# Two-layer bidirectional gated delta-rule and short-convolution trunk with gated MLP

A Trainium2 kernel in Tile, and a series of changes to it. Each change is traced through the code, then its result is given.

Each of the two layers projects a 1040-column hidden state `x`, scaled by the norm weights (the `rstd` factor is applied at evacuation), with `dense`, where weights and activations are split into high and low F32R parts and every chunk accumulates three products per k tile in one PSUM bank. Query, key and value rows feed a chunked delta-rule scan in two directions, with the triangular inverses of the 128-column chunks kept in `Pd`; gate rows and short-convolution rows are parked in DRAM tiles `szd` and `yd`. The matmuls of those parked rows and of the second half of `w_out` get a deferred priority through `mmp[0]`, so that they can fill gaps around the scan. A gated MLP in four groups follows, and the last group of the last layer also applies the final norm and stores the output. Pools with fixed slots per tag hold the SBUF and PSUM tiles, and tracked reads, writes and tile releases order the engines.

## The inputs

The reference program's inputs, by name, type and shape:

~~~text
x: float32 [1, 1024, 1024]
meta_tokens: float32 [16, 1024]
norm1_w: float32 [2, 1024]
w_in: float32 [2, 1024, 3600]
conv_qkv_w: float32 [2, 3, 1536]
a_log: float32 [2, 2, 4]
dt_bias: float32 [2, 2, 4]
dn_norm_w: float32 [2, 128]
sc_conv_w: float32 [2, 3, 512]
w_out: float32 [2, 1024, 1024]
norm2_w: float32 [2, 1024]
w_gate_up: float32 [2, 1024, 5632]
w_down: float32 [2, 2816, 1024]
final_norm_w: float32 [1024]
~~~

## The kernel

This version passes the check below.

~~~python
from contextlib import ExitStack
import concourse.bass as bass
import concourse.tile as tile
from concourse import mybir
from concourse._compat import with_exitstack
F32 = mybir.dt.float32
F32R = mybir.dt.float32r
BF16 = mybir.dt.bfloat16
AF = mybir.ActivationFunctionType
ALU = mybir.AluOpType
DEPTH = 2
D = 1024
KT = 8
NMETA = 16
L = 1040
H = 4
HD = 128
FT = 22
EPS = 1e-6
NEG = -1e30
C_ID, C_UT, C_LT, C_NF, C_NB, C_SEL, C_SEL2, C_MISC = 0, 128, 256, 384, 512, 640, 704, 720
C_W = 724
P_L = 65
P_N1, P_N2, P_CV, P_SC, P_DN = 0, 8, 16, 52, 64
P_W = 2 * P_L + 8
FULL = [(0, 348), (348, 694), (694, 1040)]
TAIL = [(16, 528), (528, 1040)]
FIN = [(16, 528), (528, 784), (784, 1040)]
GROUPS = [list(range(0, 6)), list(range(6, 12)), list(range(12, 17)), list(range(17, 22))]
@with_exitstack
def trunk(ctx: ExitStack, tc: tile.TileContext, xT, w_in, w_ba, w_out, w_gu, w_dn,
          par_d, alog_d, dtb_d, cst_d, eye_d, out):
    nc = tc.nc
    sb = ctx.enter_context(tc.tile_pool(name="sb", bufs=1))
    wp = ctx.enter_context(tc.tile_pool(name="wp", bufs=3))
    dram = ctx.enter_context(tc.tile_pool(name="dram", bufs=1, space=bass.MemoryType.DRAM))
    psp = ctx.enter_context(tc.tile_pool(name="psp", bufs=2, space=bass.MemoryType.PSUM))
    cnt = [0]
    def nm(p):
        cnt[0] += 1
        return f"{p}_{cnt[0]}"
    def big(tag, dt=F32):
        return sb.tile([128, 4, L], dt, tag=tag, name=nm(tag))
    def row(tag, dt=F32, bufs=1):
        return sb.tile([128, L], dt, tag=tag, bufs=bufs, name=nm(tag))
    def t2k(tag):
        return sb.tile([128, 4, 128], F32, tag="ck2", bufs=5, name=nm(tag))
    def c4k(tag="c"):
        return sb.tile([128, L], F32, tag="c", bufs=2, name=nm(tag))
    def bank(tag):
        return psp.tile([128, 512], F32, tag=tag, name=nm("p" + tag))
    def pa():
        return bank("a")
    turn = [0]
    def pacc():
        return bank("acc")
    def pwide():
        turn[0] += 1
        return bank(("acc", "f")[turn[0] % 2])
    def pfirst():
        turn[0] += 1
        return bank(("acc", "a")[turn[0] % 2])
    def at_prio(p):
        tc.cur_priority = p
    mm = nc.tensor.matmul
    act = nc.scalar.activation
    tt = nc.vector.tensor_tensor
    stt = nc.vector.scalar_tensor_tensor
    ts = nc.vector.tensor_scalar
    ptt = nc.gpsimd.tensor_tensor
    dma = nc.sync.dma_start
    ident = sb.tile([128, 128], F32, name="ident")
    utri = sb.tile([128, 128], F32, name="utri")
    ltri = sb.tile([128, 128], F32, name="ltri")
    sel = sb.tile([128, 8, 8], F32, name="sel")
    sel2 = sb.tile([32, 16], F32, name="sel2")
    misc = sb.tile([128, 4], F32, name="misc")
    par = sb.tile([128, P_W], F32, name="par")
    dma(par, par_d)
    dma(ident, cst_d[:, C_ID:C_ID + 128])
    dma(utri, cst_d[:, C_UT:C_UT + 128])
    dma(ltri, cst_d[:, C_LT:C_LT + 128])
    dma(sel.rearrange("p a b -> p (a b)"), cst_d[:, C_SEL:C_SEL + 64])
    dma(sel2, cst_d[0:32, C_SEL2:C_SEL2 + 16])
    dma(misc, cst_d[:, C_MISC:C_MISC + 4])
    mask16, l2scale, l2bias = misc[:, 0:1], misc[0:8, 1:2], misc[0:8, 2:3]
    ones = sb.tile([128, 128], F32, name="ones")
    nc.vector.memset(ones, 1.0)
    epsc = sb.tile([128, 1], F32, name="epsc")
    nc.vector.memset(epsc, EPS)
    onec = sb.tile([128, 1], F32, name="onec")
    nc.vector.memset(onec, 1.0)
    identb = sb.tile([128, 128], BF16, name="identb")
    negm = [sb.tile([128, 128], BF16, name="negf"), sb.tile([128, 128], BF16, name="negb")]
    ctmp = c4k()
    dma(ctmp[:, 0:256], cst_d[:, C_NF:C_NF + 256])
    nc.vector.tensor_copy(identb, ident)
    nc.vector.tensor_copy(negm[0], ctmp[:, 0:128])
    nc.vector.tensor_copy(negm[1], ctmp[:, 128:256])
    alog = sb.tile([128, 2, 8], F32, name="alog")
    dtb = sb.tile([128, 2, 8], F32, name="dtb")
    dma(alog, alog_d.partition_broadcast(128))
    dma(dtb, dtb_d.partition_broadcast(128))
    def wsplit(src, hi, lo):
        kk = src.shape[1]
        raw = wp.tile([128, 4, 128], F32, tag="raw", bufs=2, name=nm("raw"))
        dma(raw[:, 0:kk, :], src)
        act(out=hi, in_=raw[:, 0:kk, :], func=AF.Copy)
        ptt(out=lo, in0=raw[:, 0:kk, :], in1=hi.bitcast(F32), op=ALU.subtract)
    def wload(src, nk):
        res = []
        for k0 in range(0, nk, 4):
            kk = min(4, nk - k0)
            hi = wp.tile([128, 4, 128], F32R, tag="whi", name=nm("whi"))
            lo = wp.tile([128, 4, 128], F32R, tag="wlo", name=nm("wlo"))
            wsplit(src[:, k0:k0 + kk, :], hi[:, 0:kk, :], lo[:, 0:kk, :])
            for k in range(kk):
                res.append((hi[:, k, :], lo[:, k, :]))
        return res
    mmp = [None]
    def dense(ws, xs, chunks, evac, pool=None):
        for (n0, n1) in chunks:
            n = n1 - n0
            ps = (pool or pacc)()
            K = len(xs)
            here = tc.cur_priority
            if mmp[0] is not None:
                at_prio(mmp[0])
            for k in range(K):
                (wh, wl), (xh, xl) = ws[k], xs[k]
                mm(ps[:, :n], wh, xh[:, n0:n1], start=(k == 0), stop=False)
                mm(ps[:, :n], wh, xl[:, n0:n1], start=False, stop=False)
                mm(ps[:, :n], wl, xh[:, n0:n1], start=False, stop=(k == K - 1))
            if mmp[0] is not None:
                mmp[0] = tc.cur_priority
                at_prio(here)
            evac(ps[:, :n], n0, n1)
    def split_scaled(h, wcol, xh, xl):
        act(out=xh, in_=h, func=AF.Copy, scale=wcol)
        stt(out=xl, in0=h, scalar=wcol, in1=xh.bitcast(F32), op0=ALU.mult, op1=ALU.subtract)
    def add_sq(h, ss, first):
        if first:
            act(out=ss, in_=h, func=AF.Square)
        else:
            sq = c4k("sq")[:, 0:h.shape[1]]
            act(out=sq, in_=h, func=AF.Square)
            tt(out=ss, in0=ss, in1=sq, op=ALU.add)
    def finish_rstd(ss, chunks):
        for (n0, n1) in chunks:
            n = n1 - n0
            ps = pa()
            mm(ps[:, :n], ones, ss[:, n0:n1], start=True, stop=True)
            act(out=ss[:, n0:n1], in_=ps[:, :n], func=AF.Sqrt, scale=1.0 / D, bias=epsc)
            nc.vector.reciprocal(out=ss[:, n0:n1], in_=ss[:, n0:n1])
    S = [(("a0", "a1", "a2"), "a3"), (("b0", "b1", "b2"), "b3")]
    def new_x(tags):
        (t0, t1, t2), r = tags
        A, B, C = big(t0, F32R), big(t1, F32R), big(t2, F32R)
        R = [row(r, F32R, 3) for _ in range(3)] + [row(r + "f", F32R)]
        return [(A[:, k, :], B[:, k, :]) for k in range(4)] + [(C[:, k, :], R[k]) for k in range(4)]
    x = new_x(S[0])
    h0 = [big(S[1][0][0]), big(S[1][0][1])]
    ss = row("rstd")
    hv = [h0[m // 4][:, m % 4, :] for m in range(KT)]
    pre = {i: wload(w_in[0, i], KT) for i in range(1)}
    for m in range(KT):
        dma(hv[m], xT[m])
        split_scaled(hv[m], par[:, P_N1 + m:P_N1 + m + 1], *x[m])
    for m in range(KT):
        add_sq(hv[m], ss, m == 0)
    finish_rstd(ss, FULL)
    hsrc = xT
    for l in range(DEPTH):
        last = l == DEPTH - 1
        X, Y = S[l % 2], S[1 - l % 2]
        pcol = lambda c: par[:, l * P_L + c:l * P_L + c + 1]
        rstd = ss
        base = tc.cur_priority
        def inproj(i, evac, pool=None):
            ws = pre.pop(i) if i in pre else wload(w_in[l, i], KT)
            dense(ws, x, FULL, evac, pool)
        def to_row(t):
            def f(ps, n0, n1):
                tt(out=t[:, n0:n1], in0=ps, in1=rstd[:, n0:n1], op=ALU.mult)
            return f
        def trow():
            return row(Y[1], F32, 3)
        def conv(src, dst, wc):
            act(out=dst, in_=src, func=AF.Copy, scale=pcol(wc + 1))
            stt(out=dst[:, 1:L], in0=src[:, 0:L - 1], scalar=pcol(wc), in1=dst[:, 1:L], op0=ALU.mult, op1=ALU.add)
            stt(out=dst[:, 0:L - 1], in0=src[:, 1:L], scalar=pcol(wc + 2), in1=dst[:, 0:L - 1], op0=ALU.mult, op1=ALU.add)
        szd = dram.tile([4, 128, L], F32, name=nm("szd"))
        yd = dram.tile([4, 128, L], F32, name=nm("yd"))
        vkd = dram.tile([9, 128, 2, 512], F32, name=nm("vkd"))
        aqd = dram.tile([9, 2, 128, 2, 512], F32, name=nm("aqd"))
        rnd = dram.tile([8, L], F32, name=nm("rnd"))
        od = dram.tile([9, 128, 512], F32, name=nm("od"))
        hd = dram.tile([KT, 128, L], F32, name=nm("hd"))
        m0d = dram.tile([2, 2, 4, 16, 16], F32, name=nm("m0d"))
        kq = {"q": big(Y[0][1]), "k": big(Y[0][0])}
        QT, KTt = kq["q"], kq["k"]
        l2 = [bank("f"), bank("f"), bank("b")]
        for i in range(8):
            t = trow()
            inproj(i, to_row(t), pfirst if l == 0 and i < 2 else None)
            dst = (QT if i < 4 else KTt)[:, i % 4, :]
            conv(t, dst, P_CV + 3 * i)
            act(out=dst, in_=dst, func=AF.Silu)
            sq = c4k("sq")
            act(out=sq, in_=dst, func=AF.Square)
            for j, (n0, n1) in enumerate(FULL):
                mm(l2[j][0:8, :n1 - n0], sel[:, i, :], sq[:, n0:n1], start=(i == 0), stop=(i == 7), skip_group_check=True)
        r8 = c4k("r8")[0:8]
        for j, (n0, n1) in enumerate(FULL):
            act(out=r8[:, n0:n1], in_=l2[j][0:8, :n1 - n0], func=AF.Sqrt, scale=l2scale, bias=l2bias)
        nc.vector.reciprocal(out=r8, in_=r8)
        dma(rnd, r8)
        for i in range(4):
            t = trow()
            inproj(8 + i, to_row(t))
            v = trow()
            conv(t, v, P_CV + 3 * (8 + i))
            act(out=v, in_=v, func=AF.Silu)
            for c0 in (1, 5):
                ps = pa()
                for c in range(4):
                    s0 = 16 + 128 * (c0 - 1 + c)
                    nc.tensor.transpose(ps[:, c * 128:(c + 1) * 128], v[:, s0:s0 + 128], ident)
                vt = t2k("vt")
                if c0 == 1:
                    act(out=vt.rearrange("p a b -> p (a b)"), in_=ps, func=AF.Copy)
                else:
                    nc.vector.tensor_copy(vt.rearrange("p a b -> p (a b)"), ps)
                dma(vkd[c0:c0 + 4, :, 0, i * 128:(i + 1) * 128].rearrange("c p e -> p c e"), vt)
            ps = pa()
            nc.tensor.transpose(ps[0:16, 0:128], v[:, 0:16], ident)
            vt = t2k("vt")
            nc.vector.tensor_copy(vt[0:16, 0, :], ps[0:16, 0:128])
            dma(vkd[0, 0:16, 0, i * 128:(i + 1) * 128], vt[0:16, 0, :])
        for i in range(8):
            bc = c4k("bc")
            dma(bc, rnd[i].partition_broadcast(128))
            dst = (QT if i < 4 else KTt)[:, i % 4, :]
            tt(out=dst, in0=dst, in1=bc, op=ALU.mult)
        wr = wp.tile([128, 4, 128], F32, tag="raw", bufs=2, name=nm("war"))[:, 0, :].rearrange("p (k m) -> p k m", k=8)
        wb = wp.tile([128, 4, 128], F32R, tag="whi", name=nm("wba"))[:, 0:2, :].rearrange("p a (b m) -> p (a b) m", m=32)
        dma(wr, w_ba[l])
        act(out=wb[:, :, 0:16], in_=wr, func=AF.Copy)
        tt(out=wb[:, :, 16:32], in0=wr, in1=wb[:, :, 0:16].bitcast(F32), op=ALU.subtract)
        bat = c4k("bat")
        for (n0, n1) in FULL:
            ps = pacc()
            for k in range(KT):
                for j in range(2):
                    mm(ps[0:32, :n1 - n0], wb[:, k, :], x[k][j][:, n0:n1], start=(k == 0 and j == 0), stop=(k == 7 and j == 1))
            tt(out=bat[0:32, n0:n1], in0=ps[0:32, :n1 - n0], in1=rstd[0:32, n0:n1], op=ALU.mult)
        ps = pa()
        for c in range(9):
            s0 = 0 if c == 0 else 16 + 128 * (c - 1)
            mm(ps[:, c * 16:(c + 1) * 16], bat[0:32, s0:s0 + 128], sel2, start=True, stop=True)
        def small(n):
            return sb.tile([128, 2, 9, 4], F32, tag=n, name=nm(n))
        def fl(t):
            return t.rearrange("p a b c -> p (a b c)")
        beta, g, negG, negE, gl, bkd = (small(n) for n in ("beta", "g", "negG", "negE", "gl", "bkd"))
        scr = c4k("scr")
        sv = [scr[:, 72 * i:72 * i + 72] for i in range(8)]
        psv = ps[:, 0:144].rearrange("p (c q e) -> p c q e", c=9, q=2)
        for d in range(2):
            nc.vector.tensor_copy(beta[:, d], psv[:, :, 0, 4 * d:4 * d + 4])
            tt(out=sv[0][:, 36 * d:36 * d + 36].rearrange("p (c h) -> p c h", c=9), in0=psv[:, :, 1, 4 * d:4 * d + 4],
               in1=dtb[:, l, 4 * d:4 * d + 4].unsqueeze(1).to_broadcast([128, 9, 4]), op=ALU.add)
        act(out=fl(beta), in_=fl(beta), func=AF.Exp, scale=-1.0)
        ts(out=fl(beta), in0=fl(beta), scalar1=1.0, scalar2=None, op0=ALU.add)
        nc.vector.reciprocal(out=fl(beta), in_=fl(beta))
        act(out=sv[1], in_=sv[0], func=AF.Abs)
        act(out=sv[1], in_=sv[1], func=AF.Exp, scale=-1.0)
        ts(out=sv[2], in0=sv[1], scalar1=2.0, scalar2=None, op0=ALU.add)
        nc.vector.reciprocal(out=sv[2], in_=sv[2])
        tt(out=sv[1], in0=sv[1], in1=sv[2], op=ALU.mult)
        tt(out=sv[2], in0=sv[1], in1=sv[1], op=ALU.mult)
        ts(out=sv[3], in0=sv[2], scalar1=1.0 / 17.0, scalar2=None, op0=ALU.mult)
        for q in (15, 13, 11, 9, 7, 5, 3):
            stt(out=sv[3], in0=sv[3], scalar=1.0 / q, in1=sv[2], op0=ALU.add, op1=ALU.mult)
        stt(out=sv[3], in0=sv[3], scalar=1.0, in1=sv[1], op0=ALU.add, op1=ALU.mult)
        ts(out=sv[0], in0=sv[0], scalar1=0.0, scalar2=None, op0=ALU.max)
        stt(out=sv[0], in0=sv[3], scalar=2.0, in1=sv[0], op0=ALU.mult, op1=ALU.add)
        nA = scr[:, 600:608]
        act(out=nA, in_=alog[:, l, :], func=AF.Exp)
        ts(out=nA, in0=nA, scalar1=-1.0, scalar2=None, op0=ALU.mult)
        for d in range(2):
            tt(out=g[:, d], in0=sv[0][:, 36 * d:36 * d + 36].rearrange("p (c h) -> p c h", c=9),
               in1=nA[:, 4 * d:4 * d + 4].unsqueeze(1).to_broadcast([128, 9, 4]), op=ALU.mult)
            ts(out=g[:, d, 0, :], in0=g[:, d, 0, :], scalar1=mask16, scalar2=None, op0=ALU.mult)
        psG = pa()
        for d in range(2):
            mm(psG[:, 36 * d:36 * d + 36], (utri, ltri)[d], fl(g)[:, 36 * d:36 * d + 36], start=True, stop=True)
        mm(psG[:, 72:144], ones, fl(g), start=True, stop=True)
        ts(out=fl(negG), in0=psG[:, 0:72], scalar1=-1.0, scalar2=None, op0=ALU.mult)
        act(out=fl(negE), in_=psG[:, 0:72], func=AF.Exp)
        ts(out=fl(negE), in0=fl(negE), scalar1=-1.0, scalar2=None, op0=ALU.mult)
        tt(out=fl(bkd), in0=psG[:, 72:144], in1=fl(negG), op=ALU.add)
        act(out=fl(bkd), in_=fl(bkd), func=AF.Exp)
        tt(out=fl(bkd), in0=fl(bkd), in1=fl(beta), op=ALU.mult)
        act(out=fl(gl), in_=psG[:, 72:144], func=AF.Exp)
        mmp[0] = base + 1000000
        def z_tile(m):
            t = trow()
            inproj(12 + m, to_row(t))
            act(out=t, in_=t, func=AF.Silu)
            nc.gpsimd.tensor_scalar(out=t, in0=t, scalar1=pcol(P_DN), scalar2=1.0, op0=ALU.mult, op1=ALU.mult)
            dma(szd[m], t)
        for i in range(4):
            t0 = trow()
            inproj(16 + 3 * i, to_row(t0))
            t1 = trow()
            inproj(17 + 3 * i, to_row(t1))
            ptt(out=t0, in0=t0, in1=t1, op=ALU.mult)
            t2 = trow()
            conv(t0, t2, P_SC + 3 * i)
            t1 = trow()
            inproj(18 + 3 * i, to_row(t1))
            ptt(out=t2, in0=t2, in1=t1, op=ALU.mult)
            dma(yd[i], t2)
            z_tile(i)
        mmp[0] = None
        Pd = [sb.tile([128, 4 * L], F32, tag=f"P{d}", name=nm("P")) for d in range(2)]
        Pv = [p[:, 0:4096].rearrange("p (q i) -> p q i", i=128) for p in Pd]
        at0 = [sb.tile([16, 4, 16], F32, tag=f"at0{d}", name=nm("at0")) for d in range(2)]
        P0 = [sb.tile([16, 4, 16], F32, tag=f"P0{d}", name=nm("P0")) for d in range(2)]
        qd0 = sb.tile([128, 4, 16], F32, tag="qd0", name=nm("qd0"))
        dirs0 = [0] if last else [0, 1]
        mts = sb.tile([128, 4 * L], F32, tag=Y[0][2], name=nm("mt"))[0:4, 0:1536].rearrange("p (d w a b) -> p d w a b", d=2, w=3, a=16)
        for c in range(9):
            n = 16 if c == 0 else 128
            s0 = 0 if c == 0 else 16 + 128 * (c - 1)
            ps = pa()
            for h in range(H):
                nc.tensor.transpose(ps[0:n, h * 128:(h + 1) * 128], KTt[:, h, s0:s0 + n], ident)
            kt = t2k("kt")
            act(out=kt[0:n].rearrange("p a b -> p (a b)"), in_=ps[0:n], func=AF.Copy)
            dma(vkd[c, 0:n, 1, :], kt[0:n].rearrange("p a b -> p (a b)"))
            kqp = [bank("f"), bank("f")]
            for h in range(H):
                o = (h % 2) * 256
                mm(kqp[h // 2][0:n, o:o + n], KTt[:, h, s0:s0 + n], KTt[:, h, s0:s0 + n], start=True, stop=True)
                mm(kqp[h // 2][0:n, o + 128:o + 128 + n], KTt[:, h, s0:s0 + n], QT[:, h, s0:s0 + n], start=True, stop=True)
            for d in (dirs0 if c == 0 else (0, 1)):
                tri = (utri, ltri)[d]
                gr = bank("b").rearrange("p (h i) -> p h i", h=4)
                for h in range(H):
                    mm(gr[:, h, 0:n], g[0:n, d, c, h:h + 1].to_broadcast([n, 128]), tri[0:n, 0:n], start=(h == 0), stop=True, skip_group_check=True)
                aq = c4k("aq")
                at = aq[:, 0:512].rearrange("p (h i) -> p h i", h=4)
                qd = aq[:, 512:1024].rearrange("p (h i) -> p h i", h=4)
                if c > 0 or d == 1:
                    eg = t2k("eg")
                    act(out=eg[:, :, 0:n], in_=gr[:, :, 0:n], func=AF.Exp)
                    tt(out=qd0 if c == 0 else qd, in0=QT[:, :, s0:s0 + n], in1=eg[:, :, 0:n], op=ALU.mult)
                mm(gr[0:n, :, 0:n], identb[0:n, 0:n], negm[d][0:n, 0:n].unsqueeze(1).to_broadcast([n, 4, n]), start=False, stop=True, skip_group_check=True)
                dt_ = t2k("dt")
                for h in range(H):
                    act(out=dt_[0:n, h, 0:n], in_=gr[0:n, h, 0:n], func=AF.Exp, bias=negG[0:n, d, c, h:h + 1])
                for j in range(2):
                    qk = kqp[j].rearrange("p (a b i) -> p a b i", a=2, b=2)[0:n, :, 1, 0:n]
                    o_ = at0[d][:, 2 * j:2 * j + 2, :] if c == 0 else at[:, 2 * j:2 * j + 2, :]
                    tt(out=o_, in0=qk, in1=dt_[0:n, 2 * j:2 * j + 2, 0:n], op=ALU.mult)
                for h in range(H):
                    o = (h % 2) * 256
                    dst = P0[d][:, h, :] if c == 0 else Pv[d][:, (c - 1) * 4 + h, :]
                    stt(out=dst, in0=kqp[h // 2][0:n, o:o + n], scalar=beta[0:n, d, c, h:h + 1], in1=dt_[0:n, h, 0:n], op0=ALU.mult, op1=ALU.mult)
                if c > 0:
                    dma(aqd[c, d].rearrange("p a b -> p (a b)"), aq[:, 0:1024])
                else:
                    Wm, Zm, Tm = (mts[:, d, w] for w in range(3))
                    dma(m0d[d, 0].rearrange("h j i -> j h i"), P0[d])
                    dma(Wm, m0d[d, 0])
                    dma(Zm, eye_d[0:4, :, :][:, 0:16, 0:16])
                    for s in (range(15, 0, -1) if d == 0 else range(0, 15)):
                        r0, r1, a0, a1 = (0, s, s, 16) if d == 0 else (s + 1, 16, 0, s + 1)
                        sh = [4, r1 - r0, a1 - a0]
                        ptt(out=Tm[:, r0:r1, a0:a1], in0=Wm[:, r0:r1, s:s + 1].to_broadcast(sh), in1=Zm[:, s:s + 1, a0:a1].to_broadcast(sh), op=ALU.mult)
                        ptt(out=Zm[:, r0:r1, a0:a1], in0=Zm[:, r0:r1, a0:a1], in1=Tm[:, r0:r1, a0:a1], op=ALU.subtract)
                    dma(m0d[d, 1], Zm)
                    dma(P0[d], m0d[d, 1].rearrange("h j i -> j h i"))
        Z0 = P0
        top = tc.cur_priority
        for d in range(2):
            if d == 1:
                at_prio(top + 100000)
            itt = (tt, ptt)[d]
            tmp = big(Y[0][2 - d])
            W = tmp[:, 0, 0:1024].rearrange("p (a b) -> p a b", a=32)
            Tm = tmp[:, 1, 0:1024].rearrange("p (a b) -> p a b", a=32)
            Xi = tmp[:, 2, 0:1024].rearrange("p (a b) -> p a b", a=32)
            XB = tmp[:, 3, 0:1024].rearrange("p (q c) -> p q c", q=32)
            P_ = Pv[d]
            B = [slice(32 * b, 32 * b + 32) for b in range(4)]
            dma(Xi, eye_d)
            for b in range(4):
                nc.vector.transpose(out=W[B[b]], in_=P_[B[b], :, B[b]].rearrange("p q i -> p i q"))
            for j in (range(0, 31) if d == 0 else range(31, 0, -1)):
                i0, i1, a0, a1 = (j + 1, 32, 0, j + 1) if d == 0 else (0, j, j, 32)
                sh = [128, i1 - i0, a1 - a0]
                itt(out=Tm[:, i0:i1, a0:a1], in0=W[:, i0:i1, j:j + 1].to_broadcast(sh), in1=Xi[:, j:j + 1, a0:a1].to_broadcast(sh), op=ALU.mult)
                itt(out=Xi[:, i0:i1, a0:a1], in0=Xi[:, i0:i1, a0:a1], in1=Tm[:, i0:i1, a0:a1], op=ALU.subtract)
            for b in range(4):
                nc.vector.transpose(out=P_[B[b], :, B[b]].rearrange("p q i -> p i q"), in_=Xi[B[b]])
                nc.vector.transpose(out=XB[B[b]].rearrange("p q c -> p c q"), in_=Xi[B[b]].rearrange("p i c -> p c i"))
            pairs = [(0, 1), (2, 3)] if d == 0 else [(3, 2), (1, 0)]
            QS = tmp[:, 2, 0:1024].rearrange("p (q c) -> p q c", q=32)
            X64 = tmp[:, 0:2, :].rearrange("p a b -> p (a b)")[:, 0:2048].rearrange("p (q c) -> p q c", q=32)
            for pi, (f, s) in enumerate(pairs):
                for qh in range(2):
                    qs = slice(16 * qh, 16 * qh + 16)
                    ps = pa().rearrange("p (q c) -> p q c", c=32)
                    for q in range(16):
                        mm(ps[B[s], q, :], P_[B[f], 16 * qh + q, B[s]], XB[B[f], 16 * qh + q, :], start=True, stop=True)
                    act(out=QS[B[s], qs, :], in_=ps[B[s]], func=AF.Copy, scale=-1.0)
                    ps = pa().rearrange("p (q c) -> p q c", c=32)
                    for q in range(16):
                        mm(ps[B[f], q, :], QS[B[s], 16 * qh + q, :], P_[B[s], 16 * qh + q, B[s]], start=True, stop=True)
                    act(out=P_[B[f], qs, B[s]], in_=ps[B[f]], func=AF.Copy)
                    if pi == 0:
                        ps = pa().rearrange("p (q c) -> p q c", c=32)
                        for q in range(16):
                            mm(ps[B[s], q, :], P_[B[s], 16 * qh + q, B[s]], QS[B[s], 16 * qh + q, :], start=True, stop=True)
                        fo, so = 32 * (f % 2), 32 * (s % 2)
                        act(out=X64[B[s], qs, fo:fo + 32], in_=ps[B[s]], func=AF.Copy)
                        nc.gpsimd.tensor_copy(X64[B[f], qs, fo:fo + 32], XB[B[f], qs, :])
                        nc.gpsimd.tensor_copy(X64[B[s], qs, so:so + 32], XB[B[s], qs, :])
                        nc.gpsimd.memset(X64[B[f], qs, so:so + 32], 0.0)
            F_, S_ = (slice(0, 64), slice(64, 128)) if d == 0 else (slice(64, 128), slice(0, 64))
            for qh in range(4):
                qs = slice(8 * qh, 8 * qh + 8)
                ps = pa().rearrange("p (q c) -> p q c", c=64)
                for q in range(8):
                    mm(ps[S_, q, :], P_[F_, 8 * qh + q, S_], X64[F_, 8 * qh + q, :], start=True, stop=True)
                act(out=X64[S_, qs, :], in_=ps[S_], func=AF.Copy, scale=-1.0)
                ps = pa().rearrange("p (q c) -> p q c", c=64)
                for q in range(8):
                    mm(ps[F_, q, :], X64[S_, 8 * qh + q, :], P_[S_, 8 * qh + q, S_], start=True, stop=True)
                act(out=P_[F_, qs, S_], in_=ps[F_], func=AF.Copy)
        at_prio(top + 50000)
        rec = sb.tile([128, 4 * L], F32, tag=Y[0][2], name=nm("rec"))
        O = big(Y[0][1])
        St = [t2k("S") for _ in range(2)]
        vvs = [c4k("vv") for _ in range(2)]
        bk = [[bank("f"), bank("f")], [bank("b"), bank("b")]]
        fin = row(Y[1] + "f")
        nfin = [0]
        done = set()
        def v4(t, p=128):
            return t[0:p].rearrange("p (h e) -> p h e", h=4)
        def scan_step(d, c, first, final):
            n = 16 if c == 0 else 128
            s0 = 0 if c == 0 else 16 + 128 * (c - 1)
            base = d * 2048
            V, K, A, Qd = (rec[:, base + 512 * i:base + 512 * i + 512].rearrange("p (h e) -> p h e", h=4) for i in range(4))
            dma(V[0:n].rearrange("p h e -> p (h e)"), vkd[c, 0:n, 0, :])
            if not final:
                dma(K[0:n].rearrange("p h e -> p (h e)"), vkd[c, 0:n, 1, :])
            if c > 0:
                dma(A.rearrange("p h e -> p (h e)"), aqd[c, d, :, 0, :])
                if not first:
                    dma(Qd.rearrange("p h e -> p (h e)"), aqd[c, d, :, 1, :])
                Zs = [Pv[d][:, (c - 1) * 4 + h, :] for h in range(4)]
                As = [A[:, h, :] for h in range(4)]
                Qs = [Qd[:, h, :] for h in range(4)]
            else:
                Zs = [Z0[d][:, h, :] for h in range(4)]
                As = [at0[d][:, h, :] for h in range(4)]
                Qs = [qd0[:, h, :] for h in range(4)]
            b0, b1 = (v4(t) for t in bk[d])
            vv = vvs[d]
            vn, vs = v4(vv[:, 0:512]), v4(vv[:, 512:1024])
            if first:
                r = V
            else:
                ks = b0
                for h in range(H):
                    mm(ks[0:n, h, :], KTt[:, h, s0:s0 + n], St[d][:, h, :], start=True, stop=True)
                r = vn
                for h in range(H):
                    stt(out=r[0:n, h, :], in0=ks[0:n, h, :], scalar=negE[0:n, d, c, h:h + 1], in1=V[0:n, h, :], op0=ALU.mult, op1=ALU.add)
            vr = b1
            for h in range(H):
                mm(vr[0:n, h, :], Zs[h], r[0:n, h, :], start=True, stop=True)
            need_o = not (c == 0 and d == 0)
            for h in range(H):
                if not final:
                    act(out=vs[0:n, h, :], in_=vr[0:n, h, :], func=AF.Copy, scale=bkd[0:n, d, c, h:h + 1])
            if need_o:
                for h in range(H):
                    act(out=vn[0:n, h, :], in_=vr[0:n, h, :], func=AF.Copy, scale=beta[0:n, d, c, h:h + 1])
            if not final:
                su = b0
                for h in range(H):
                    mm(su[:, h, :], K[0:n, h, :], vs[0:n, h, :], start=True, stop=True)
            extra = None
            if c == 0 and d == 1:
                vr2 = b0
                for h in range(H):
                    mm(vr2[0:n, h, :], Z0[0][:, h, :], V[0:n, h, :], start=True, stop=True)
                extra = v4(vv[:, 512:1024])
                for h in range(H):
                    act(out=extra[0:n, h, :], in_=vr2[0:n, h, :], func=AF.Copy, scale=beta[0:n, 0, 0, h:h + 1])
            if need_o:
                po = b1
                for h in range(H):
                    if not first:
                        mm(po[0:n, h, :], Qs[h], St[d][:, h, :], start=True, stop=False, skip_group_check=True)
                    mm(po[0:n, h, :], As[h], vn[0:n, h, :], start=first, stop=extra is None, skip_group_check=True)
                    if extra is not None:
                        mm(po[0:n, h, :], at0[0][:, h, :], extra[0:n, h, :], start=False, stop=True, skip_group_check=True)
            if not final:
                for h in range(H):
                    if first:
                        nc.vector.tensor_copy(St[d][:, h, :], su[:, h, :])
                    else:
                        stt(out=St[d][:, h, :], in0=St[d][:, h, :], scalar=gl[:, d, c, h:h + 1], in1=su[:, h, :], op0=ALU.mult, op1=ALU.add)
            if need_o:
                pof = po[0:n].rearrange("p h e -> p (h e)")
                if c > 0 and c not in done:
                    done.add(c)
                    o = t2k("o")
                    act(out=o.rearrange("p h e -> p (h e)"), in_=pof, func=AF.Copy)
                    dma(od[c], o.rearrange("p h e -> p (h e)"))
                else:
                    finalize(c, n, s0, po, pof)
        def finalize(c, n, s0, po, pof):
            ob = fin[:, 512 * (nfin[0] % 2):512 * (nfin[0] % 2) + 512]
            nfin[0] += 1
            o = ob[0:n].rearrange("p (h e) -> p h e", h=4)
            sz = O[:, :, s0:s0 + n]
            dma(sz, szd[:, :, s0:s0 + n].rearrange("m p t -> p m t"))
            if c > 0:
                dma(ob[0:n], od[c])
                tt(out=ob[0:n], in0=pof, in1=ob[0:n], op=ALU.add)
            else:
                nc.vector.tensor_copy(ob[0:n], pof)
            pt = v4(pa())
            st = sb.tile([128, 4], F32, tag="st", bufs=2, name=nm("st"))
            for h in range(H):
                act(out=pt[0:n, h, :], in_=o[:, h, :], func=AF.Square, accum_out=st[0:n, h:h + 1])
            act(out=st[0:n], in_=st[0:n], func=AF.Sqrt, scale=1.0 / HD, bias=epsc[0:n])
            nc.vector.reciprocal(out=st[0:n], in_=st[0:n])
            tt(out=o, in0=o, in1=st[0:n].unsqueeze(2).to_broadcast([n, 4, 128]), op=ALU.mult)
            for h in range(H):
                nc.tensor.transpose(pt[:, h, 0:n], o[:, h, :], ident[0:n, 0:n])
            tt(out=sz, in0=pt[:, :, 0:n], in1=sz, op=ALU.mult)
        for s in range(9):
            scan_step(0, s, s == 0, s == 8)
            if s < 8 or not last:
                scan_step(1, 8 - s, s == 0, s == (7 if last else 8))
        mmp[0] = base + 2000000
        chunks = TAIL if last else FULL
        hb = [big(X[0][0]), big(X[0][1])]
        hr = [hb[m // 4][:, m % 4, :] for m in range(KT)]
        t0 = 16 if last else 0
        yh = big(X[0][2], F32R)
        ys = []
        for i in range(4):
            t = trow()
            dma(t, yd[i])
            yl = row(X[1], F32R, 3) if i < 3 else row(X[1] + "f", F32R)
            act(out=yh[:, i, :], in_=t, func=AF.Copy)
            ptt(out=yl, in0=t, in1=yh[:, i, :].bitcast(F32), op=ALU.subtract)
            ys.append((yh[:, i, :], yl))
        def add_h(m):
            def f(ps, n0, n1):
                tt(out=hr[m][:, n0:n1], in0=ps, in1=hr[m][:, n0:n1], op=ALU.add)
            return f
        for m in range(KT):
            dma(hr[m][:, t0:L], hsrc[m][:, t0:L])
            dense(wload(w_out[l, m, :, 4:8, :], 4), ys, chunks, add_h(m))
        mmp[0] = None
        oh, ol = (sb.tile([128, 4, L], F32R, tag=f"P{d}", name=nm("o")) for d in range(2))
        for (n0, n1) in chunks[1:] + chunks[:1]:
            for h in range(H):
                act(out=oh[:, h, n0:n1], in_=O[:, h, n0:n1], func=AF.Copy)
                tt(out=ol[:, h, n0:n1], in0=O[:, h, n0:n1], in1=oh[:, h, n0:n1].bitcast(F32), op=ALU.subtract)
        os_ = [(oh[:, h, :], ol[:, h, :]) for h in range(H)]
        at_prio(base + 3000000)
        x2 = new_x(Y)
        ss = row("rstd")
        for m in range(KT):
            dense(wload(w_out[l, m, :, 0:4, :], 4), os_, chunks, add_h(m), pwide)
            cut = lambda t: t[:, t0:L]
            split_scaled(cut(hr[m]), pcol(P_N2 + m), cut(x2[m][0]), cut(x2[m][1]))
            add_sq(cut(hr[m]), cut(ss), m == 0)
        finish_rstd(ss, chunks)
        rstd2 = ss
        ah, al = (sb.tile([128, 4, L], F32R, tag=f"P{d}", name=nm("a")) for d in range(2))
        ax = big(X[0][2], F32R)
        slots = [(ah[:, i, :], al[:, i, :]) for i in range(4)] + [(ax[:, i, :], ax[:, 2 + i, :]) for i in range(2)]
        def frow():
            return row(X[1], F32, 3)
        for gi, grp in enumerate(GROUPS):
            for fi, f in enumerate(grp):
                t = frow()
                def ev_g(ps, n0, n1):
                    tt(out=t[:, n0:n1], in0=ps, in1=rstd2[:, n0:n1], op=ALU.mult)
                dense(wload(w_gu[l, f, 0], KT), x2, chunks, ev_g, pwide)
                act(out=t[:, t0:L], in_=t[:, t0:L], func=AF.Silu)
                ptt(out=t[:, t0:L], in0=t[:, t0:L], in1=rstd2[:, t0:L], op=ALU.mult)
                u = frow()
                def ev_u(ps, n0, n1):
                    tt(out=u[:, n0:n1], in0=ps, in1=t[:, n0:n1], op=ALU.mult)
                    a_h, a_l = slots[fi]
                    act(out=a_h[:, n0:n1], in_=u[:, n0:n1], func=AF.Copy)
                    tt(out=a_l[:, n0:n1], in0=u[:, n0:n1], in1=a_h[:, n0:n1].bitcast(F32), op=ALU.subtract)
                dense(wload(w_gu[l, f, 1], KT), x2, chunks, ev_u, pwide)
            lastg = gi == len(GROUPS) - 1
            if lastg:
                ss = row("rstd")
                if not last:
                    x = new_x(Y)
            wd = lambda m: wload(w_dn[l, m, :, grp[0]:grp[-1] + 1, :], len(grp))
            sl = slots[:len(grp)]
            if not (last and lastg):
                for m in range(KT):
                    dense(wd(m), sl, chunks, add_h(m), pwide)
                    if lastg:
                        split_scaled(hr[m], par[:, (l + 1) * P_L + P_N1 + m:(l + 1) * P_L + P_N1 + m + 1], *x[m])
                        dma(hd[m], hr[m])
                        add_sq(hr[m], ss, m == 0)
            else:
                kk = len(grp)
                wr = [big(Y[0][i], F32R).rearrange("p a b -> p (a b)")[:, 0:4096].rearrange("p (k m) -> p k m", m=128) for i in range(3)]
                wds = []
                for m in range(KT):
                    o_ = (m if m < 6 else m - 6) * kk
                    hi = wr[0 if m < 6 else 2][:, o_:o_ + kk]
                    o_ += 0 if m < 6 else 2 * kk
                    lo = wr[1 if m < 6 else 2][:, o_:o_ + kk]
                    for k0 in range(0, kk, 4):
                        k1 = min(k0 + 4, kk)
                        wsplit(w_dn[l, m, :, grp[0] + k0:grp[0] + k1, :], hi[:, k0:k1], lo[:, k0:k1])
                    wds.append([(hi[:, k], lo[:, k]) for k in range(kk)])
                for (n0, n1) in FIN:
                    for m in range(KT):
                        dense(wds[m], sl, [(n0, n1)], add_h(m), pwide)
                        add_sq(hr[m][:, n0:n1], ss[:, n0:n1], m == 0)
                        act(out=hr[m][:, n0:n1], in_=hr[m][:, n0:n1], func=AF.Copy, scale=par[:, 2 * P_L + m:2 * P_L + m + 1])
                    finish_rstd(ss, [(n0, n1)])
                    for m in range(KT):
                        (tt if m % 2 == 0 else ptt)(out=hr[m][:, n0:n1], in0=hr[m][:, n0:n1], in1=ss[:, n0:n1], op=ALU.mult)
                        dma(out[m][:, n0 - 16:n1 - 16], hr[m][:, n0:n1])
        if not last:
            finish_rstd(ss, FULL)
        hsrc = hd
_NAMES = ["xT", "w_in", "w_ba", "w_out", "w_gu", "w_dn", "par", "alog", "dtb", "cst", "eye"]
def layout(**inp):
    import numpy as np
    f = lambda n: np.asarray(inp[n], dtype=None)
    a = {}
    h = np.concatenate([f("meta_tokens"), f("x")[0]], axis=0)
    a["xT"] = np.ascontiguousarray(h.T).reshape(8, 128, L)
    def tiles(w, kt):
        d, k, m = w.shape
        return np.ascontiguousarray(w.reshape(d, kt, 128, m // 128, 128).transpose(0, 3, 2, 1, 4))
    wi = f("w_in")
    order = [wi[:, :, 0:2048]]
    for i in range(4):
        for base in (2576, 3088, 2064):
            order.append(wi[:, :, base + 128 * i:base + 128 * i + 128])
    a["w_in"] = tiles(np.concatenate(order, axis=2), 8)
    a["w_ba"] = np.ascontiguousarray(wi[:, :, 2048:2064].reshape(DEPTH, 8, 128, 16).transpose(0, 2, 1, 3))
    a["w_out"] = tiles(f("w_out"), 8)
    gu = tiles(f("w_gate_up"), 8)
    a["w_gu"] = np.ascontiguousarray(gu.reshape(DEPTH, 2, FT, 128, 8, 128).transpose(0, 2, 1, 3, 4, 5))
    a["w_dn"] = tiles(f("w_down"), FT)
    par = np.zeros((128, P_W), np.float32)
    for l in range(DEPTH):
        o = l * P_L
        par[:, o + P_N1:o + P_N1 + 8] = f("norm1_w")[l].reshape(8, 128).T
        par[:, o + P_N2:o + P_N2 + 8] = f("norm2_w")[l].reshape(8, 128).T
        par[:, o + P_CV:o + P_CV + 36] = f("conv_qkv_w")[l].reshape(3, 12, 128).transpose(2, 1, 0).reshape(128, 36)
        par[:, o + P_SC:o + P_SC + 12] = f("sc_conv_w")[l].reshape(3, 4, 128).transpose(2, 1, 0).reshape(128, 12)
        par[:, o + P_DN] = f("dn_norm_w")[l]
    par[:, 2 * P_L:2 * P_L + 8] = f("final_norm_w").reshape(8, 128).T
    a["par"] = par
    a["alog"] = np.ascontiguousarray(f("a_log").reshape(DEPTH, 8))
    a["dtb"] = np.ascontiguousarray(f("dt_bias").reshape(DEPTH, 8))
    cst = np.zeros((128, C_W), np.float32)
    i = np.arange(128)
    cst[:, C_ID:C_ID + 128] = np.eye(128)
    cst[:, C_UT:C_UT + 128] = i[:, None] <= i[None, :]
    cst[:, C_LT:C_LT + 128] = i[:, None] >= i[None, :]
    cst[:, C_NF:C_NF + 128] = np.where(i[:, None] > i[None, :], NEG, 0.0)
    cst[:, C_NB:C_NB + 128] = np.where(i[:, None] < i[None, :], NEG, 0.0)
    cst[:, C_SEL:C_SEL + 64] = np.eye(8).reshape(1, 64)
    cst[0:16, C_SEL2:C_SEL2 + 16] = np.eye(16)
    cst[16:32, C_SEL2:C_SEL2 + 16] = np.eye(16)
    cst[0:16, C_MISC] = 1.0
    cst[0:4, C_MISC + 1] = HD
    cst[4:8, C_MISC + 1] = 1.0
    cst[0:4, C_MISC + 2] = HD * EPS
    cst[4:8, C_MISC + 2] = EPS
    a["cst"] = cst
    a["eye"] = np.ascontiguousarray(np.broadcast_to(np.eye(32, dtype=np.float32), (128, 32, 32)))
    return a
def kernel(**inputs):
    import numpy as np
    import concourse.bacc as bacc
    from concourse.bass_utils import run_bass_kernel_spmd
    nc = bacc.Bacc("TRN2", target_bir_lowering=False, num_devices=1)
    arrays, args = {}, []
    lay = layout(**inputs)
    for name in _NAMES:
        arrays[f"in_{name}"] = lay[name]
        args.append(nc.dram_tensor(f"in_{name}", lay[name].shape, mybir.dt.from_np(lay[name].dtype), kind="ExternalInput").ap())
    args.append(nc.dram_tensor("out_0", (8, 128, 1024), F32, kind="ExternalOutput").ap())
    with tile.TileContext(nc, schedule_with_timeline_sim=True) as tc:
        trunk(tc, *args)
    r = run_bass_kernel_spmd(nc, [arrays], core_ids=[0])
    o = np.asarray(r.results[0]["out_0"]).reshape(1024, 1024)
    return np.ascontiguousarray(o.T).reshape(1, 1024, 1024)
~~~

## The check

Each version is built for the chip and then run in the instruction-level simulator with its race detector on. The run must end, and the outputs must be finite and agree with the reference within bounds. A version can fail by a data race (a PSUM bank conflict among them), a semaphore race, a deadlock, NaN or inf, wrong values, a read of memory that it has not written, or a refusal by the build. The simulator fills memory that was never written with NaN and refuses most reads of bytes that still belong to an earlier tile. Tile gives a tile its slot at its first write; tiles of one tag take their slots in the order in which the code first writes them, while other ready work may be reordered; a deadlock over slots is found when the kernel is built.

## Change 1, to the kernel above

~~~diff
--- before.py
+++ after.py
@@ -529,31 +529,31 @@
                 else:
                     finalize(c, n, s0, po, pof)
         def finalize(c, n, s0, po, pof):
-            ob = fin[:, 512 * (nfin[0] % 2):512 * (nfin[0] % 2) + 512]
-            nfin[0] += 1
-            o = ob[0:n].rearrange("p (h e) -> p h e", h=4)
-            sz = O[:, :, s0:s0 + n]
+            tb = trow()
+            o = tb[0:n, 0:512].rearrange("p (h e) -> p h e", h=4)
+            sz = tb[:, 512:1024].rearrange("p (h e) -> p h e", h=4)[:, :, 0:n]
             dma(sz, szd[:, :, s0:s0 + n].rearrange("m p t -> p m t"))
             if c > 0:
-                dma(ob[0:n], od[c])
-                tt(out=ob[0:n], in0=pof, in1=ob[0:n], op=ALU.add)
+                dma(tb[0:n, 0:512], od[c])
+                tt(out=tb[0:n, 0:512], in0=pof, in1=tb[0:n, 0:512], op=ALU.add)
             else:
-                nc.vector.tensor_copy(ob[0:n], pof)
-            pt = v4(pa())
+                nc.vector.tensor_copy(tb[0:n, 0:512], pof)
             st = sb.tile([128, 4], F32, tag="st", bufs=2, name=nm("st"))
             for h in range(H):
-                act(out=pt[0:n, h, :], in_=o[:, h, :], func=AF.Square, accum_out=st[0:n, h:h + 1])
+                act(out=po[0:n, h, :], in_=o[:, h, :], func=AF.Square, accum_out=st[0:n, h:h + 1])
             act(out=st[0:n], in_=st[0:n], func=AF.Sqrt, scale=1.0 / HD, bias=epsc[0:n])
             nc.vector.reciprocal(out=st[0:n], in_=st[0:n])
             tt(out=o, in0=o, in1=st[0:n].unsqueeze(2).to_broadcast([n, 4, 128]), op=ALU.mult)
+            pt = v4(pa())
             for h in range(H):
                 nc.tensor.transpose(pt[:, h, 0:n], o[:, h, :], ident[0:n, 0:n])
-            tt(out=sz, in0=pt[:, :, 0:n], in1=sz, op=ALU.mult)
+            tt(out=O[:, :, s0:s0 + n], in0=pt[:, :, 0:n], in1=sz, op=ALU.mult)
         for s in range(9):
             scan_step(0, s, s == 0, s == 8)
             if s < 8 or not last:
                 scan_step(1, 8 - s, s == 0, s == (7 if last else 8))
-        mmp[0] = base + 2000000
+        main = tc.cur_priority
+        at_prio(base + 2000000)
         chunks = TAIL if last else FULL
         hb = [big(X[0][0]), big(X[0][1])]
         hr = [hb[m // 4][:, m % 4, :] for m in range(KT)]
@@ -563,7 +563,7 @@
         for i in range(4):
             t = trow()
             dma(t, yd[i])
-            yl = row(X[1], F32R, 3) if i < 3 else row(X[1] + "f", F32R)
+            yl = row(X[1], F32R, 4)
             act(out=yh[:, i, :], in_=t, func=AF.Copy)
             ptt(out=yl, in0=t, in1=yh[:, i, :].bitcast(F32), op=ALU.subtract)
             ys.append((yh[:, i, :], yl))
~~~

The change makes `finalize` keep its rows in a `trow()` tile instead of `fin` and `O` and write its squares to `po` instead of `pt`, replaces `mmp[0] = base + 2000000` with `at_prio(base + 2000000)`, and requests all four `yl` rows under tag `X[1]` with `bufs` 4. Two things are to be checked: whether the four `yl` rows, alive together, each have a slot, and whether `finalize`'s `tb` rows get and free `Y[1]` slots without a circular wait.

`row` hands its third argument to `sb.tile` as `bufs`, and all tiles of one tag in a pool share one set of that many slots. Before the layer loop, `x = new_x(S[0])` asks for `row(r, F32R, 3)` three times with `r` equal to `"a3"`, so tag `a3` of pool `sb` is set up with three slots. In layer 0 `X` is `S[0]`, so `X[1]` is `"a3"` as well. The line `yl = row(X[1], F32R, 4)` then asks the same pool for the same tag with four. One tag cannot have both counts, so the request at `i` equal to 0 is refused.

`finalize` takes `tb` from `trow()`, which is `row(Y[1], F32, 3)`, the count that tag already has. Each `tb` is last read by the multiply into `O`, so in code order one of three slots is live and no circle forms there.

The conflict of counts arises in the `tile()` call itself, while `trunk` is being traced and before any slot is handed out. The build ends there.

Verdict: the build refuses it.

Result: the version was refused by the build.

~~~text
AssertionError: In a pool, same tags must have the same bufs, align_bytes and offset, but bufs 4 != 3 or align_bytes 32 != 32 or offset None != None for a3
  line 716, in kernel: trunk(tc, *args)
  line 566, in trunk: yl = row(X[1], F32R, 4)
  line 45, in row: return sb.tile([128, L], dt, tag=tag, bufs=bufs, name=nm(tag))
~~~

## Change 2, to the kernel above

~~~diff
--- before.py
+++ after.py
@@ -57,9 +57,6 @@
     def pwide():
         turn[0] += 1
         return bank(("acc", "f")[turn[0] % 2])
-    def pfirst():
-        turn[0] += 1
-        return bank(("acc", "a")[turn[0] % 2])
     def at_prio(p):
         tc.cur_priority = p
     mm = nc.tensor.matmul
@@ -117,23 +114,16 @@
             for k in range(kk):
                 res.append((hi[:, k, :], lo[:, k, :]))
         return res
-    mmp = [None]
     def dense(ws, xs, chunks, evac, pool=None):
         for (n0, n1) in chunks:
             n = n1 - n0
             ps = (pool or pacc)()
             K = len(xs)
-            here = tc.cur_priority
-            if mmp[0] is not None:
-                at_prio(mmp[0])
             for k in range(K):
                 (wh, wl), (xh, xl) = ws[k], xs[k]
                 mm(ps[:, :n], wh, xh[:, n0:n1], start=(k == 0), stop=False)
                 mm(ps[:, :n], wh, xl[:, n0:n1], start=False, stop=False)
                 mm(ps[:, :n], wl, xh[:, n0:n1], start=False, stop=(k == K - 1))
-            if mmp[0] is not None:
-                mmp[0] = tc.cur_priority
-                at_prio(here)
             evac(ps[:, :n], n0, n1)
     def split_scaled(h, wcol, xh, xl):
         act(out=xh, in_=h, func=AF.Copy, scale=wcol)
@@ -202,7 +192,7 @@
         l2 = [bank("f"), bank("f"), bank("b")]
         for i in range(8):
             t = trow()
-            inproj(i, to_row(t), pfirst if l == 0 and i < 2 else None)
+            inproj(i, to_row(t), pwide if l == 0 and i < 2 else None)
             dst = (QT if i < 4 else KTt)[:, i % 4, :]
             conv(t, dst, P_CV + 3 * i)
             act(out=dst, in_=dst, func=AF.Silu)
@@ -303,8 +293,9 @@
         act(out=fl(bkd), in_=fl(bkd), func=AF.Exp)
         tt(out=fl(bkd), in0=fl(bkd), in1=fl(beta), op=ALU.mult)
         act(out=fl(gl), in_=psG[:, 72:144], func=AF.Exp)
-        mmp[0] = base + 1000000
-        def z_tile(m):
+        main = tc.cur_priority
+        at_prio(base + 1000000)
+        for m in range(4):
             t = trow()
             inproj(12 + m, to_row(t))
             act(out=t, in_=t, func=AF.Silu)
@@ -322,8 +313,7 @@
             inproj(18 + 3 * i, to_row(t1))
             ptt(out=t2, in0=t2, in1=t1, op=ALU.mult)
             dma(yd[i], t2)
-            z_tile(i)
-        mmp[0] = None
+        at_prio(main)
         Pd = [sb.tile([128, 4 * L], F32, tag=f"P{d}", name=nm("P")) for d in range(2)]
         Pv = [p[:, 0:4096].rearrange("p (q i) -> p q i", i=128) for p in Pd]
         at0 = [sb.tile([16, 4, 16], F32, tag=f"at0{d}", name=nm("at0")) for d in range(2)]
@@ -553,7 +543,8 @@
             scan_step(0, s, s == 0, s == 8)
             if s < 8 or not last:
                 scan_step(1, 8 - s, s == 0, s == (7 if last else 8))
-        mmp[0] = base + 2000000
+        main = tc.cur_priority
+        at_prio(base + 2000000)
         chunks = TAIL if last else FULL
         hb = [big(X[0][0]), big(X[0][1])]
         hr = [hb[m // 4][:, m % 4, :] for m in range(KT)]
@@ -574,7 +565,7 @@
         for m in range(KT):
             dma(hr[m][:, t0:L], hsrc[m][:, t0:L])
             dense(wload(w_out[l, m, :, 4:8, :], 4), ys, chunks, add_h(m))
-        mmp[0] = None
+        at_prio(main)
         oh, ol = (sb.tile([128, 4, L], F32R, tag=f"P{d}", name=nm("o")) for d in range(2))
         for (n0, n1) in chunks[1:] + chunks[:1]:
             for h in range(H):
@@ -712,7 +703,7 @@
         arrays[f"in_{name}"] = lay[name]
         args.append(nc.dram_tensor(f"in_{name}", lay[name].shape, mybir.dt.from_np(lay[name].dtype), kind="ExternalInput").ap())
     args.append(nc.dram_tensor("out_0", (8, 128, 1024), F32, kind="ExternalOutput").ap())
-    with tile.TileContext(nc, schedule_with_timeline_sim=True) as tc:
+    with tile.TileContext(nc) as tc:
         trunk(tc, *args)
     r = run_bass_kernel_spmd(nc, [arrays], core_ids=[0])
     o = np.asarray(r.results[0]["out_0"]).reshape(1024, 1024)
~~~

The change removes `mmp` and `pfirst`, lets layer 0's first two `inproj` calls use `pwide`, puts both deferred blocks under `at_prio`, runs the `z` tiles first, and drops `schedule_with_timeline_sim`. Two things are to be checked: whether the deferred blocks get their `Y[1]` rows and `acc` banks in code order, and whether every `pwide` bank of tag `f` gets a slot beside `l2[0]` and `l2[1]`.

The block under `at_prio(base + 1000000)` holds one `Y[1]` row per `z` tile, then at most two in the short convolution (`t0` with `t1`, `t0` with `t2`, `t2` with the new `t1`), against three slots. Each `acc` bank is read only by its `to_row` multiply, so one of two is live. That place holds.

Tag `f` has two slots. `turn[0]` is 0 when layer 0 starts and is raised before indexing, so the three chunks of `i` equal to 0 use `f`, `acc`, `f`, and those of `i` equal to 1 use `acc`, `f`, `acc`. The first two `f` banks end with their evacuations. Then the `sel` matmuls of `i` equal to 0 first write `l2[0]` and `l2[1]`, which take both slots.

Chunk (348, 694) of `i` equal to 1 now needs an `f` bank. `l2` is released only after `act(out=r8[:, n0:n1], ...)`, which needs the `sel` matmuls through `i` equal to 7. The one of `i` equal to 1 needs `sq`, hence `conv` of the whole row `t`, hence the chunk that is waiting. The circle is closed.

Verdict: it deadlocks.

Result: the version deadlocked.

~~~text
DeadlockException: Deadlock detected!
Tile a0_569_5262 (needed by I-5285, InstDMACopy from kernel.py::566) is waiting for a slot of tag 'a0' of pool 'sb' (bufs=1); all of that tag's slots are held by a0_2_98.
Tile a1_570_5263 (needed by I-5481, InstDMACopy from kernel.py::566) is waiting for a slot of tag 'a1' of pool 'sb' (bufs=1); all of that tag's slots are held by a1_3_99.
Tile whi_61_386 (needed by I-390, InstActivation from kernel.py::105) is waiting for a slot of tag 'whi' of pool 'wp' (bufs=3); all of that tag's slots are held by whi_47_280, whi_50_286, whi_58_380.
Tile raw_74_488 (needed by I-489, InstDMACopy from kernel.py::104) is waiting for a slot of tag 'raw' of pool 'wp' (bufs=2); all of that tag's slots are held by raw_63_388, raw_71_482.
[cut]
~~~

## Change 3, to the kernel above

~~~diff
--- before.py
+++ after.py
@@ -131,9 +131,6 @@
                 mm(ps[:, :n], wh, xh[:, n0:n1], start=(k == 0), stop=False)
                 mm(ps[:, :n], wh, xl[:, n0:n1], start=False, stop=False)
                 mm(ps[:, :n], wl, xh[:, n0:n1], start=False, stop=(k == K - 1))
-            if mmp[0] is not None:
-                mmp[0] = tc.cur_priority
-                at_prio(here)
             evac(ps[:, :n], n0, n1)
     def split_scaled(h, wcol, xh, xl):
         act(out=xh, in_=h, func=AF.Copy, scale=wcol)
~~~

The change deletes the lines in `dense` that save the advanced priority in `mmp[0]` and return to `here` after the matmuls. Two things are to be checked: whether successive `dense` calls that all start from the same `mmp[0]` can still take `acc` banks and weight slots in code order, and whether the code after `mmp[0] = None` can be scheduled from the priority then in `tc.cur_priority`.

A chunk's bank from `pacc()` is written by its own matmuls (24 in `inproj`, 12 in the `w_out` block) and read by one evacuation, so code order keeps one of two `acc` banks live. `wload` of eight k tiles takes two of three `whi` and two of three `wlo` slots, last read by the third chunk. Restarting at one `mmp[0]` gives several chunks equal priorities, yet the check has tiles of one tag first written in code order. The earliest unissued instruction therefore has its inputs produced and finds a slot whose earlier accessors have all gone ahead. Within a bank, tracked writes keep the matmul with `start=(k == 0)` first.

After the first `mmp[0] = None`, `tc.cur_priority` stays a little past `base + 1000000`, and the chunk loop counts on from there to `top`. After the second, the copies into `oh` and `ol` follow a little past `base + 2000000`, and `at_prio(base + 3000000)` then sets the priority anew. The chunk loop reads `KTt`, `QT`, `g`, `beta` and `negG`, all written earlier. `kqp` takes two `f` banks whose former holders `l2[0]` and `l2[1]` end at the `r8` activation; `Pd` takes `P0` and `P1`, last used by `ah` and `al` in the layer before. None of these waits on later code, so a larger number only delays them, and the values stay the same.

Verdict: it passes the check.

Result: the version passed the check.

## Change 4, to the kernel above

~~~diff
--- before.py
+++ after.py
@@ -712,7 +712,7 @@
         arrays[f"in_{name}"] = lay[name]
         args.append(nc.dram_tensor(f"in_{name}", lay[name].shape, mybir.dt.from_np(lay[name].dtype), kind="ExternalInput").ap())
     args.append(nc.dram_tensor("out_0", (8, 128, 1024), F32, kind="ExternalOutput").ap())
-    with tile.TileContext(nc, schedule_with_timeline_sim=True) as tc:
+    with tile.TileContext(nc) as tc:
         trunk(tc, *args)
     r = run_bass_kernel_spmd(nc, [arrays], core_ids=[0])
     o = np.asarray(r.results[0]["out_0"]).reshape(1024, 1024)
~~~

The change builds the kernel with `tile.TileContext(nc)`, leaving out `schedule_with_timeline_sim=True`. Two things are to be checked: whether the matmuls that `dense` issues at `mmp[0]` obtain `acc` banks and `whi`/`wlo` slots without a circular wait in the order the default scheduler picks, and whether the three `trow()` slots of `Y[1]` free in time for the `z_tile` and short-convolution rows in that order.

With `mmp[0]` set, `dense` puts a chunk's matmuls (24 in `inproj`, 12 in the `w_out` block) at the deferred priority and its evacuation at `here`. Each `acc` bank is written by one chunk and read by one evacuation, so code order keeps one of two live. `wload(w_in[l, i], KT)` takes two `whi` and two `wlo` tiles out of three slots each, last read in the third chunk. By the check, tiles of one tag are first written in code order whichever scheduler picks the rest. The earliest unissued instruction thus has all its producers behind it and finds a released slot, so no circular wait can close.

`trow()` has three slots. In the loop `t0` and `t1` are live together, then `t0` and `t2`, then `t2` and the new `t1`: two rows at most. The first `ptt` ends the first `t1`, `conv(t0, t2, P_SC + 3 * i)` ends `t0`, and `dma(yd[i], t2)` ends `t2`. `z_tile` then holds a single row until `dma(szd[m], t)`. None of these readers waits on later code, so the rows free in any schedule, and tracked dependencies fix the values.

Verdict: it passes the check.

Result: the version passed the check.

## Change 5, to the kernel above

~~~diff
--- before.py
+++ after.py
@@ -553,7 +553,8 @@
             scan_step(0, s, s == 0, s == 8)
             if s < 8 or not last:
                 scan_step(1, 8 - s, s == 0, s == (7 if last else 8))
-        mmp[0] = base + 2000000
+        main = tc.cur_priority
+        at_prio(base + 2000000)
         chunks = TAIL if last else FULL
         hb = [big(X[0][0]), big(X[0][1])]
         hr = [hb[m // 4][:, m % 4, :] for m in range(KT)]
~~~

The change replaces `mmp[0] = base + 2000000` with saving `tc.cur_priority` in `main` and calling `at_prio(base + 2000000)`, so that everything after the scan takes that priority until `base + 3000000`. Two things are to be checked: whether `hb`, `yh` and the `yl` rows get the slots of `x` without a circular wait, and whether `oh` and `ol` can take tags `P0` and `P1` at this priority once the scan has read `Pv`.

In layer 0, `x` holds tags `a0`, `a1` and `a2` with one slot each, three rows of `a3` and one of `a3f`. `hb` asks for `a0` and `a1`, `yh` for `a2`, and `yl` for three rows of `a3` and one of `a3f`: exactly the same counts. The last reader of `x` in code is the `dense` of `z_tile(3)`, which needs weights, an `acc` bank and a `Y[1]` row, and nothing of this block. Once it and the earlier readers of `x` have run, all of these slots are released. The row `t` that loads `yd[i]` is one of three in `Y[1]`. Layer 1 repeats these counts on the `b` tags. `mmp[0]` is still `None` from the first block, so `dense` adds no further jump.

`P0` and `P1` have one slot each, held by `Pd`. Their last readers are the `vr` matmuls of `scan_step`, through `Zs`. `oh` is first written from `O`, which `finalize` fills during the scan, and that first write waits until the last of those matmuls has released the slot; `ol` reads `oh`. No scan instruction reads `oh`, `ol`, `hb` or `ys`, so the scan finishes at its own priority and both slots free. No circle exists.

Verdict: it passes the check.

Result: the version passed the check.

## Change 6, on top of change 5

~~~diff
--- before.py
+++ after.py
@@ -117,23 +117,16 @@
             for k in range(kk):
                 res.append((hi[:, k, :], lo[:, k, :]))
         return res
-    mmp = [None]
     def dense(ws, xs, chunks, evac, pool=None):
         for (n0, n1) in chunks:
             n = n1 - n0
             ps = (pool or pacc)()
             K = len(xs)
-            here = tc.cur_priority
-            if mmp[0] is not None:
-                at_prio(mmp[0])
             for k in range(K):
                 (wh, wl), (xh, xl) = ws[k], xs[k]
                 mm(ps[:, :n], wh, xh[:, n0:n1], start=(k == 0), stop=False)
                 mm(ps[:, :n], wh, xl[:, n0:n1], start=False, stop=False)
                 mm(ps[:, :n], wl, xh[:, n0:n1], start=False, stop=(k == K - 1))
-            if mmp[0] is not None:
-                mmp[0] = tc.cur_priority
-                at_prio(here)
             evac(ps[:, :n], n0, n1)
     def split_scaled(h, wcol, xh, xl):
         act(out=xh, in_=h, func=AF.Copy, scale=wcol)
@@ -303,8 +296,9 @@
         act(out=fl(bkd), in_=fl(bkd), func=AF.Exp)
         tt(out=fl(bkd), in0=fl(bkd), in1=fl(beta), op=ALU.mult)
         act(out=fl(gl), in_=psG[:, 72:144], func=AF.Exp)
-        mmp[0] = base + 1000000
-        def z_tile(m):
+        main = tc.cur_priority
+        at_prio(base + 1000000)
+        for m in range(4):
             t = trow()
             inproj(12 + m, to_row(t))
             act(out=t, in_=t, func=AF.Silu)
@@ -322,8 +316,7 @@
             inproj(18 + 3 * i, to_row(t1))
             ptt(out=t2, in0=t2, in1=t1, op=ALU.mult)
             dma(yd[i], t2)
-            z_tile(i)
-        mmp[0] = None
+        at_prio(main)
         Pd = [sb.tile([128, 4 * L], F32, tag=f"P{d}", name=nm("P")) for d in range(2)]
         Pv = [p[:, 0:4096].rearrange("p (q i) -> p q i", i=128) for p in Pd]
         at0 = [sb.tile([16, 4, 16], F32, tag=f"at0{d}", name=nm("at0")) for d in range(2)]
@@ -575,7 +568,7 @@
         for m in range(KT):
             dma(hr[m][:, t0:L], hsrc[m][:, t0:L])
             dense(wload(w_out[l, m, :, 4:8, :], 4), ys, chunks, add_h(m))
-        mmp[0] = None
+        at_prio(main)
         oh, ol = (sb.tile([128, 4, L], F32R, tag=f"P{d}", name=nm("o")) for d in range(2))
         for (n0, n1) in chunks[1:] + chunks[:1]:
             for h in range(H):
@@ -713,7 +706,7 @@
         arrays[f"in_{name}"] = lay[name]
         args.append(nc.dram_tensor(f"in_{name}", lay[name].shape, mybir.dt.from_np(lay[name].dtype), kind="ExternalInput").ap())
     args.append(nc.dram_tensor("out_0", (8, 128, 1024), F32, kind="ExternalOutput").ap())
-    with tile.TileContext(nc, schedule_with_timeline_sim=True) as tc:
+    with tile.TileContext(nc) as tc:
         trunk(tc, *args)
     r = run_bass_kernel_spmd(nc, [arrays], core_ids=[0])
     o = np.asarray(r.results[0]["out_0"]).reshape(1024, 1024)
~~~

The change removes `mmp` from `dense`, gives whole blocks their priority through `at_prio` with a return to `main`, moves the four `z` tiles before the short-convolution loop, and drops `schedule_with_timeline_sim`. Two things are to be checked: whether the block at `base + 1000000` gets its `Y[1]` rows and `acc` banks in code order, and whether `oh` and `ol`, back at `main`, get tags `P0` and `P1` without a circular wait.

The block at `base + 1000000` runs four `z` tiles, each holding one `Y[1]` row until `dma(szd[m], t)`, and then the short convolutions, with at most two rows live (`t0` with `t1`, `t0` with `t2`, `t2` with the new `t1`) against three slots. Every chunk takes one `acc` bank of two, read by one `to_row` multiply. Weights take two of three `whi` slots. Tiles of one tag are first written in code order, so the earliest unissued instruction always finds its producers done and a slot released, under either scheduler. `finalize` reads `szd` later in code, so having the `z` tiles first leaves its input in place.

After the `w_out` block, `at_prio(main)` returns `oh` and `ol` to the priority that followed the scan. They may therefore come before the block at `base + 2000000`. `P0` and `P1` are held by `Pd` until the last `vr` matmul of each direction that reads `Pv`, and `oh` needs only `O`. The `w_out` block reads `ys` and `hr`, never `O` or `oh`, so neither side waits on the other. The later `add_h` calls on `os_` are ordered after it through `hr`.

Verdict: it passes the check.

Result: the version passed the check.

## Change 7, on top of change 4

~~~diff
--- before.py
+++ after.py
@@ -610,7 +610,7 @@
                     a_h, a_l = slots[fi]
                     act(out=a_h[:, n0:n1], in_=u[:, n0:n1], func=AF.Copy)
                     tt(out=a_l[:, n0:n1], in0=u[:, n0:n1], in1=a_h[:, n0:n1].bitcast(F32), op=ALU.subtract)
-                dense(wload(w_gu[l, f, 1], KT), x2, chunks, ev_u, pwide)
+                dense(wload(w_gu[l, f, 1], KT), x2, chunks, ev_u)
             lastg = gi == len(GROUPS) - 1
             if lastg:
                 ss = row("rstd")
@@ -620,27 +620,15 @@
             sl = slots[:len(grp)]
             if not (last and lastg):
                 for m in range(KT):
-                    dense(wd(m), sl, chunks, add_h(m), pwide)
+                    dense(wd(m), sl, chunks, add_h(m))
                     if lastg:
                         split_scaled(hr[m], par[:, (l + 1) * P_L + P_N1 + m:(l + 1) * P_L + P_N1 + m + 1], *x[m])
                         dma(hd[m], hr[m])
                         add_sq(hr[m], ss, m == 0)
             else:
-                kk = len(grp)
-                wr = [big(Y[0][i], F32R).rearrange("p a b -> p (a b)")[:, 0:4096].rearrange("p (k m) -> p k m", m=128) for i in range(3)]
-                wds = []
-                for m in range(KT):
-                    o_ = (m if m < 6 else m - 6) * kk
-                    hi = wr[0 if m < 6 else 2][:, o_:o_ + kk]
-                    o_ += 0 if m < 6 else 2 * kk
-                    lo = wr[1 if m < 6 else 2][:, o_:o_ + kk]
-                    for k0 in range(0, kk, 4):
-                        k1 = min(k0 + 4, kk)
-                        wsplit(w_dn[l, m, :, grp[0] + k0:grp[0] + k1, :], hi[:, k0:k1], lo[:, k0:k1])
-                    wds.append([(hi[:, k], lo[:, k]) for k in range(kk)])
                 for (n0, n1) in FIN:
                     for m in range(KT):
-                        dense(wds[m], sl, [(n0, n1)], add_h(m), pwide)
+                        dense(wd(m), sl, [(n0, n1)], add_h(m))
                         add_sq(hr[m][:, n0:n1], ss[:, n0:n1], m == 0)
                         act(out=hr[m][:, n0:n1], in_=hr[m][:, n0:n1], func=AF.Copy, scale=par[:, 2 * P_L + m:2 * P_L + m + 1])
                     finish_rstd(ss, [(n0, n1)])
~~~

The change sends the `ev_u` and down-projection `dense` calls to `pacc` instead of `pwide`, and has the final group load its weights through `wd(m)` for each `FIN` chunk instead of keeping them in `wr`. Two things are to be checked: whether the repeated `wload` calls rotate through the three `whi` and `wlo` slots without a circular wait, and whether the two `acc` banks suffice for `ev_u` and `add_h`.

The last group is `range(17, 22)`, so `wd(m)` loads five k tiles as four and one: two `whi` and two `wlo` tiles, against three slots each. `FIN` has three chunks and there are eight `m`, hence 24 loads. Each load serves one `dense` call of 15 matmuls, which are its last readers, so code order holds two of three slots when the next `wload` begins, and both are finished. Each `raw` tile is read by the `act` and the `ptt` of its own `wsplit`, one of two slots. First writes within a tag follow code order, so the rotation always finds a finished tile. Only the slices `0:kk` that `wsplit` wrote are read.

`ev_u` reads its bank once, in the multiply by `t`; the split into `slots[fi]` works on `u` in SBUF. `add_h` reads its bank once as well. So one `acc` bank is live while the other can fill, and two suffice. The widest chunk is 512 columns, one bank of 512 F32 values. Gate calls still alternate `acc` and `f` with one reader per bank, and `finish_rstd` uses tag `a`, so no bank is held across calls.

Verdict: it passes the check.

Result: the version passed the check.
